# A change to a kernel

A Trainium2 kernel in raw Bass for eight cores. Each change is traced through the code before it is run; then its result is given, and at the end why.

## The inputs

From the reference program:

~~~python
D_MODEL = 1024
BATCH = 1
SEQ = 256
DEPTH = 2
N_A = DEPTH // 2
N_B = DEPTH - N_A
S5_GROUP = 16
S5_WIDTH = D_MODEL
S5_GROUPS = S5_WIDTH // S5_GROUP
S5_STATE = 64
HEAD_DIM = 64
N_HEADS = D_MODEL // HEAD_DIM
N_KV_HEADS = 4
Q_PER_KV = N_HEADS // N_KV_HEADS
WINDOW = 128
ATTN_BLOCK = 128
ROPE_THETA = 10000.0
PEER_HEADS = 8
PEER_KEY_DIM = 128
PEER_HALF = PEER_KEY_DIM // 2
PEER_N_KEYS = 128
PEER_N_EXPERTS = PEER_N_KEYS * PEER_N_KEYS
PEER_TOPK = 16
PEER_TOKEN_BLOCK = 128
N_COND = 6 * DEPTH + 4
RMS_EPS = 1e-6
NEG_INF = -1e30
kernel_name = "yoco_s5_swa_sink_peer_adaln"
_drawn_inputs = setup_inputs
def setup_inputs(seed: int = 0) -> dict:
    key = jax.random.key(seed)
    ks = jax.random.split(key, 32)
    f32 = jnp.float32
    B, S, D = BATCH, SEQ, D_MODEL
    def nrm(k, shape, s):
        return jax.random.normal(k, shape, f32) * s
    G, P, C = S5_GROUPS, S5_STATE, S5_GROUP
    n = jnp.arange(P, dtype=f32)
    return {
        "x": nrm(ks[0], (B, S, D), 1.0),
        "c": nrm(ks[1], (B, D), 1.0),
        "positions": jnp.broadcast_to(jnp.arange(S, dtype=jnp.int32)[None, :], (B, S)),
        "w_cond": nrm(ks[2], (D, N_COND * D), 0.5 * D ** -0.5),
        "b_cond": nrm(ks[3], (N_COND * D,), 0.02),
        "norm_mix": 1.0 + nrm(ks[4], (DEPTH, D), 0.02),
        "norm_ffn": 1.0 + nrm(ks[5], (DEPTH, D), 0.02),
        "s5_w_in": nrm(ks[6], (N_A, D, S5_WIDTH), D ** -0.5),
        "s5_a_re": -0.5 + nrm(ks[7], (N_A, G, P), 0.01),
        "s5_a_im": math.pi * n + nrm(ks[8], (N_A, G, P), 0.01),
        "s5_log_dt": jax.random.uniform(ks[9], (N_A, G), f32, math.log(1e-3), math.log(1e-1)),
        "s5_b_re": nrm(ks[10], (N_A, G, P, C), (2 * C) ** -0.5),
        "s5_b_im": nrm(ks[11], (N_A, G, P, C), (2 * C) ** -0.5),
        "s5_c_re": nrm(ks[12], (N_A, G, C, P), P ** -0.5),
        "s5_c_im": nrm(ks[13], (N_A, G, C, P), P ** -0.5),
        "s5_d": nrm(ks[14], (N_A, G, C), 1.0),
        "s5_w_glu": nrm(ks[15], (N_A, S5_WIDTH, S5_WIDTH), S5_WIDTH ** -0.5),
        "s5_b_glu": nrm(ks[16], (N_A, S5_WIDTH), 0.02),
        "s5_w_out": nrm(ks[17], (N_A, S5_WIDTH, D), S5_WIDTH ** -0.5),
        "kv_norm": 1.0 + nrm(ks[18], (D,), 0.02),
        "w_kv": nrm(ks[19], (D, 2 * N_KV_HEADS * HEAD_DIM), D ** -0.5),
        "attn_w_q": nrm(ks[20], (N_B, D, N_HEADS * HEAD_DIM), D ** -0.5),
        "attn_sinks": nrm(ks[21], (N_B, N_HEADS), 0.5),
        "attn_w_o": nrm(ks[22], (N_B, N_HEADS * HEAD_DIM, D), (N_HEADS * HEAD_DIM) ** -0.5),
        "peer_w_q": nrm(ks[23], (DEPTH, D, PEER_HEADS * PEER_KEY_DIM), D ** -0.5),
        "peer_sub_keys": nrm(ks[24], (DEPTH, PEER_HEADS, 2, PEER_N_KEYS, PEER_HALF), PEER_HALF ** -0.5),
        "peer_u": nrm(ks[25], (DEPTH, PEER_N_EXPERTS, D), D ** -0.5),
        "peer_v": nrm(ks[26], (DEPTH, PEER_N_EXPERTS, D), 1.0),
        "final_norm": 1.0 + nrm(ks[27], (D,), 0.02),
    }
def setup_inputs(seed=0):
    import zlib
    import numpy as np
    out = dict(_drawn_inputs(seed))
    spreads = {}
    factors = {'norm_mix': 3.529,
     's5_a_re': 22.349,
     's5_b_glu': 5.266,
     'kv_norm': 7.239,
     'attn_sinks': 64.0,
     'final_norm': 9.979}
    for name, (base, spread) in spreads.items():
        noise = np.random.default_rng([zlib.crc32(name.encode()), seed]).standard_normal(out[name].shape)
        drawn = base * np.exp(spread * noise) if base else spread * noise
        out[name] = jnp.asarray(drawn.astype(out[name].dtype))
    for name, factor in factors.items():
        out[name] = (out[name] * factor).astype(out[name].dtype)
    return out
~~~

## The kernel

This version passes the check below. Parts that the changes do not touch are left out, as marked.

~~~python
from contextlib import ExitStack
import concourse.bass as bass
from concourse import mybir
import numpy as np
F32 = mybir.dt.float32
I32 = mybir.dt.int32
U32 = mybir.dt.uint32
BF16 = mybir.dt.bfloat16
ALU = mybir.AluOpType
ACT = mybir.ActivationFunctionType
AX = mybir.AxisListType
CORES = 8
P = 128
D = 1024
KC = D // P
T = 256
OWN = T // CORES
HEADS = 8
TOPK = 16
PAIRS = 32
SLOTS = 4
# ... lines 22 to 26 left out
QUAD = P // OWN
SEEN = 5
# ... lines 29 to 34 left out
EXPERT_SLOTS = HEADS * TOPK // QUAD
# ... lines 36 to 40 left out
GATHERS = 13
ORDER = [(_k, _g, _s) for _g in range(SEEN + 1) for _k in "uv" for _s in range(EXPERT_SLOTS)]
GATHER_AT = {which: n for n, which in enumerate(ORDER)}
USED = {}
_count = {"dot": 0, "sum": 0}
for _k in "uv":
    for _g in range(SEEN + 1):
        for _s in range(EXPERT_SLOTS):
# ... lines 49 to 52 left out
CHAIN = [("attn_q", 8), ("w_kv", 4), ("w_o", 8), ("peer_q1", 8)]
CHAIN_AT = {"attn_q": 0, "w_kv": 8, "w_o": 12, "peer_q1": 20}
CHAIN_SLOTS = 8
CHAIN_PLACE = {}
for _name, _slots, _use in (("attn_q", range(8), 1), ("w_kv", range(4), 2), ("w_o", range(4, 8), 2)):
    for _m, _k in enumerate(_slots):
        CHAIN_PLACE[_name, _m] = (_k, _use)
LAST_OF_0 = 2 * SEEN * EXPERT_SLOTS - GATHERS
LATE_ROWS = [("w_o", _m) for _m in range(4, KC)] + [("peer_q1", _m) for _m in range(KC)]
LATE_PLACE = {_which: (LAST_OF_0 + _i) % GATHERS for _i, _which in enumerate(LATE_ROWS)}
COND_GROUPS = [(0, 1), (2, 3, 4), (5, 6, 7), (12, 13), (8, 9, 10), (11, 14, 15)]
PE_COLS = 16
FIRST_COLS = 16
EARLY_COLS = 43
OWN_COLS = 3
COND_SLOTS = OWN_COLS + 4
EARLY_WITH = [0] * 8 + [2, 0, 0, 5, 6, 2, 2, 2, 2, 2, 2] + [1] * 13
GLU_COLS, OUT_COLS, QUERY_COLS = (1, 1, 1, 1, 2, 2, 1, 1), (1, 1, 1, 1, 1, 1, 1, 1), (1, 2, 1, 2, 1, 1, 1, 1)
BEFORE_GLU, BEFORE_QUERY = 12, 3
# ... lines 72 to 77 stand in the diff
        COND_AT[_n] = len(COND_AT)
COND_FIRST = [sum(len(g) for g in COND_GROUPS[:k]) * KC for k in range(len(COND_GROUPS) + 1)]
AT = {_name: sum(_count for _, _count in STREAM[:_i]) for _i, (_name, _) in enumerate(STREAM)}
# ... lines 81 to 83 left out
        self.eng, self.sem, self.n = eng, sem, 0
# ... lines 85 to 87 left out
    def sync(self):
        self.eng.wait_ge(self.sem, self.n)
def build(nc, x_t, own_mask_d, c_col_d, c_row_d, b_cond, norms, ident_d, time_d, w_cond0, w_cond, w_in, w_glu, w_out,
          s5_lam, s5_b, s5_c, s5_d, b_glu, peer_wq0, keys_d, u_tab0, u_tab1, v_tab0, v_tab1,
          w_kv, attn_wq, w_o, peer_wq1, small_d, pos_d, out_t):
    ctx = ExitStack()
    with ctx:
        def sb(name, shape, dt=F32, c=ctx):
            return c.enter_context(nc.sbuf_tensor(name, shape, dt))
        def sem(name):
            return ctx.enter_context(nc.semaphore(name))
# ... lines 99 to 101 left out
        own_mask = sb("own_mask", [P, T])
        cond = sb("cond", [P, P])
        bcond = sb("bcond", [P, P])
        norm_sb = sb("norm_sb", [P, 6, KC])
        gs = sb("gs", [P, 6, KC])
        c_row = sb("c_row", [P, D])
        c_col = sb("c_col", [P, KC])
        cring = sb("cring", [P, OWN_COLS, D])
        eps_sb = sb("eps_sb", [P, 3])
# ... lines 111 to 116 stand in the diff
            n = 1
            for s in shape:
                n *= s
            v = big[:, at:at + n]
            if dt is not None:
                v = v.bitcast(dt)
            if len(shape) == 2:
                return v.rearrange("p (a b) -> p a b", a=shape[0])
            if len(shape) == 3:
                return v.rearrange("p (a b c) -> p a b c", a=shape[0], b=shape[1])
            if len(shape) == 4:
                return v.rearrange("p (a b c d) -> p a b c d", a=shape[0], b=shape[1], c=shape[2])
            return v
# ... lines 130 to 133 left out
        cond0 = [area(at, D) for at in (26624, 27648, 28672, 29696, 16384, 17408)]
# ... lines 135 to 137 left out
        b_wide = [area(at, 2, PAIRS, 32) for at in (14336, 12288)]
# ... lines 139 to 142 left out
        cond_rows = area(30720, 2, 512)
# ... lines 144 to 148 left out
        gathered = area(2560, GATHERS, D)
# ... lines 150 to 155 left out
        h_tok = area(20480, 2, D)
        spread = area(22528, 2, EXPERT_SLOTS, OWN)
        y_tok = area(24576, D)
# ... lines 159 to 170 left out
        id_f = area(r_at + 448, EXPERT_SLOTS)
        ids = area(r_at + 900, 3, EXPERT_SLOTS, dt=U32)
        gate = area(r_at + 740, 2, 2, TOPK)
        act_sum = area(r_at + 804, 2, EXPERT_SLOTS)
# ... lines 175 to 186 left out
        angle = area(32064, 5, 3, 32)
        rsin, rcos = angle[:, 3], angle[:, 4]
        h_kv = area(0, KC, P)
# ... lines 190 to 195 stand in the diff
        tt = sb("tt", [P, STEPS_N], c=s5_mem)
        sm = sb("sm", [P, 78, PAIRS], c=s5_mem)
        prod = sb("prod", [P, 2, 1024], c=s5_mem)
# ... lines 199 to 205 stand in the diff
        part = [prod[:, k].rearrange(half_of, c=2, a=PAIRS) for k in range(2)]
        by_cos, by_sin = (prod[:, k, 0:512].rearrange(half_of, c=4, a=2) for k in range(2))
        turned, state = wz[:, 0], wz[:, 1]
# ... lines 209 to 213 left out
        NORM_MEM = [([squares[:, 0], squares[:, 1]], norm0[:, 0], norm0[:, 1])] + \
            [([sq[:, 0:4], sq[:, 4:8]], std, rstd)] * 4
        late = ExitStack()
        cond_late = sb("cond_late", [P, COND_SLOTS - OWN_COLS, D], c=late)
        chain_late = sb("chain_late", [P, 4, D], c=late)
        late.close()
        cond_slot = [cring[:, k] for k in range(OWN_COLS)] + [cond_late[:, k] for k in range(COND_SLOTS - OWN_COLS)]
        chain_slot = [ring[:, k].rearrange("p a b -> p (a b)") for k in range(SLOTS)] + \
            [chain_late[:, k] for k in range(CHAIN_SLOTS - SLOTS)]
        sb("late_rest", [P, 8 * D])
        late = ExitStack()
        sb("below_scan_cols", [P, 128], c=late)
        scan_cols = sb("scan_cols", [P, 2, D], c=late)
        late.close()
        EARLY_AGAIN = 11
        act_gelu = sb("act_gelu", [P, 2, EXPERT_SLOTS])
        kT = sb("kT", [P, 4, KEYS_N])
        vN = sb("vN", [P, 2, 256])
        h_own = sb("h_own", [P, KC, OWN])
        q_own = sb("q_own", [P, KC, OWN])
# ... lines 234 to 241 stand in the diff
        upper = ctx.enter_context(nc.psum_tensor("upper", [P, 2, 512], F32))
        bank = [lower[:, 0], lower[:, 1], *(inner[:, q] for q in range(4)), upper[:, 0], upper[:, 1]]
        s_const = sem("s_const")
# ... lines 245 to 259 left out
        s_cdone = sem("s_cdone")
# ... lines 261 to 312 left out
        s_cond = [sem(f"s_cond{i}") for i in range(COND_SLOTS)]
        s_chain = [sem(f"s_chain{i}") for i in range(CHAIN_SLOTS)]
        s_late = sem("s_late")
        s_used = sem("s_used")
# ... lines 317 to 342 left out
        s_oev = sem("s_oev")
        s_hf = sem("s_hf")
        s_pqtok = sem("s_pqtok")
# ... lines 346 to 351 stand in the diff
            [(gathered[:, k], (s_pulse, KC)) for k in range(5)] + [(gathered[:, k], (s_y, KC)) for k in range(5, 9)] + \
            [(gathered[:, k], (s_cdone, 7)) for k in range(9, 11)]
        TOGETHER = 7
        s_early_first = sem("s_early_first")
        s_early = [s_early_first] * TOGETHER + [sem(f"s_early{i}") for i in range(TOGETHER, len(early_place))]
        SOURCE = {"w_in": w_in, "w_glu": w_glu, "w_out": w_out, "peer_q0": peer_wq0,
                  "w_kv": w_kv, "attn_q": attn_wq, "w_o": w_o, "peer_q1": peer_wq1}
        U_TAB, V_TAB = (u_tab0, u_tab1), (v_tab0, v_tab1)
        MIX0, FFN0, KVN, MIX1, FFN1, FINAL = range(6)
        SCALE = [1, 4, 13, 7, 10, 15]
        SHIFT = [0, 3, 12, 6, 9, 14]
        def vec(n, ch):
            return cond[:, COND_AT[n] * KC + ch:COND_AT[n] * KC + ch + 1]
        def done(name):
            return s_used, CHAIN_AT[name] + dict(CHAIN)[name]
        def summed(g):
            return s_vsum, USED["v", g, EXPERT_SLOTS - 1][1]
        def vec8(n, width):
            return cond[:, COND_AT[n] * KC:COND_AT[n] * KC + KC].unsqueeze(2).broadcast_to([P, KC, width])
        def window(g):
            a = T - OWN * (g % SEEN + 1)
# ... lines 373 to 384 stand in the diff
            sp.dma_start(lam[:], s5_lam).then_inc(s_lam, 16)
            sp.dma_start(c_col[:], c_col_d).then_inc(s_ccol, 16)
            sp.dma_start(xT[:], x_t).then_inc(s_const, 16)
            sp.dma_start(own_mask[:], own_mask_d).then_inc(s_const, 16)
            sp.dma_start(small, small_d).then_inc(s_small, 16)
            sp.dma_start(pos_i, pos_d).then_inc(s_small, 16)
            def load_first(i):
                if i >= len(cond0):
                    sp.wait_ge(s_cpe, i - len(cond0) + 1)
                sp.dma_start(cond0[i % len(cond0)], w_cond0[i]).then_inc(s_c0[i % len(cond0)], 16)
            for i in range(16):
                load_first(i)
            def load_block(n):
                if n >= SLOTS:
                    sp.wait_ge(s_plain, n - SLOTS + 1)
                name, m = BLOCKS[n]
                sp.dma_start(ring[:, n % SLOTS].rearrange("p a b -> p (a b)"), SOURCE[name][m])\
                    .then_inc(s_slot[n % SLOTS], 16)
            def load_early(i):
                k, use = early_at(i)
                if use > 1:
                    sp.wait_ge(s_cdone, i - EARLY_AGAIN + 1 + FIRST_COLS - PE_COLS)
                elif early_place[k][1]:
                    sp.wait_ge(*early_place[k][1])
                sp.dma_start(early_place[k][0], w_cond[i]).then_inc(s_early[k], 16)
# ... lines 410 to 414 left out
            for n in range(SLOTS, len(BLOCKS)):
                if n == AT["peer_q0"]:
                    sp.wait_ge(s_plain, AT["w_out"])
                    sp.dma_start(KEYS, keys_d[0]).then_inc(s_keys, 16)
                load_block(n)
                for _ in range(EARLY_WITH[n]):
                    load_early(early)
# ... lines 422 to 433 stand in the diff
                    sp.wait_ge(s_used, k + 1)
                sp.dma_start(chain_slot[k], SOURCE[name][m]).then_inc(s_chain[k], 16)
            def load_late(i):
                name, m = LATE_ROWS[i]
                by, count = USED[ORDER[LAST_OF_0 + i]]
                sp.wait_ge({"dot": s_dot, "sum": s_vsum}[by], count)
                sp.dma_start(gathered[:, LATE_PLACE[name, m]], SOURCE[name][m]).then_inc(s_late, 16)
            column = EARLY_COLS
            def load_columns(n):
                nonlocal column
                for _ in range(n):
                    load_column(column)
                    column += 1
# ... lines 447 to 449 left out
            sp.wait_ge(s_cdone, OWN_COLS + FIRST_COLS - PE_COLS)
            load_columns(OWN_COLS)
            for m in range(SLOTS):
                sp.wait_ge(s_plain, len(BLOCKS) - SLOTS + m + 1)
                load_chain("attn_q", m)
            sp.wait_ge(s_plain, len(BLOCKS))
            load_rows("attn_q", range(SLOTS, 8))
            load_columns(PHASE_COLS[1] - OWN_COLS)
            load_columns(PHASE_COLS[2])
            load_columns(PHASE_COLS[3])
            sp.wait_ge(s_sc, SEEN)
            sp.dma_start(KEYS, keys_d[1]).then_inc(s_keys, 16)
# ... lines 462 to 471 stand in the diff
        @block.gpsimd
        def _(pool):
# ... lines 474 to 477 left out
            nc.gpsimd.memset(c_pad[:], 0.0).then_inc(s_ones, 1)
            nc.gpsimd.memset(halves[:], 0.0).then_inc(s_ones, 1)
            pool.wait_ge(s_ones, 6)
            nc.gpsimd.memset(halves[0:64, 0:1], 1.0).then_inc(s_ones, 1)
            pool.wait_ge(s_ones, 7)
            nc.gpsimd.memset(halves[64:P, 1:2], 1.0).then_inc(s_ones, 1)
# ... lines 484 to 492 left out
            for n, (table, g, s) in enumerate(ORDER):
                if table == "u" and s % TOPK == 0:
                    pool.wait_ge(s_ids, 2 * g + s // TOPK + 1)
                if n >= GATHERS:
                    by, count = USED[ORDER[n - GATHERS]]
                    pool.wait_ge(used[by], count)
# ... lines 499 to 503 left out
        def _(act):
# ... lines 505 to 512 left out
            nc.scalar.activation(c_pad[:, :, 0], c_col[:], ACT.Silu).then_inc(s_silu, 1)
# ... lines 514 to 519 left out
            for dst, src in ((bcond[:], b_cond), (norm_sb[:], norms), (ident[:], ident_d)):
# ... lines 521 to 528 left out
            def root(k):
                act.wait_ge(s_ms, k + 1)
                width = T if k == 0 else KEYS_N
                nc.scalar.activation(NORM_MEM[k][1][:, 0:width], bank[6][:, 0:width], ACT.Sqrt, scale=1.0 / D,
# ... lines 533 to 538 left out
            def evacuate(m):
                act.wait_ge(s_plain, m + 1)
                nc.scalar.copy(uT[:, m].rearrange("p i k -> p k i"),
# ... lines 542 to 547 left out
            def into_out(i):
                for m in range(4):
                    act.wait_ge(s_into, 4 * i + m + 1)
                    nc.scalar.copy(into_state[:, i, 2 * m:2 * m + 2].rearrange("p a b c -> p (a b c)"), bank[m][:, :])\
                        .then_inc(s_intoev, 1)
            def row_out(n):
                act.wait_ge(s_cpe, 8 * n + 8)
                nc.scalar.copy(cond_rows[:, n], bank[4 + n][:, :]).then_inc(s_rows, 1)
            def c_out(k):
                act.wait_ge(s_cset, k)
                src = (c_part if k % 2 else part[0])
                for g in range(2):
                    rows = slice(64 * g, 64 * g + 64)
                    nc.scalar.copy(c_wide[rows, k, :, :, 16 * g:16 * g + 16], src[rows]).then_inc(s_cwide, 1)
            def decay_of(ch):
                if ch >= 2:
                    act.wait_ge(s_scan, ch - 1)
                nc.scalar.copy(decay[:, ch % 2, :, 1:STEPS_N],
# ... lines 566 to 568 left out
            for half in range(2):
                nc.scalar.activation(NORM_MEM[0][0][half], xT[:, half * 4:half * 4 + 4], ACT.Square)\
# ... lines 571 to 594 left out
            for g in range(2):
                rows = slice(64 * g, 64 * g + 64)
                nc.scalar.copy(c_wide[rows, 0, 0, :, 16 * g:16 * g + 16], c_in[rows, 0]).then_inc(s_cwide, 1)
# ... lines 598 to 612 left out
            for half in range(2):
                nc.scalar.copy(direct[:, 4 * half:4 * half + 4].rearrange("p a b c -> p (a b c)"), bank[6 + half][:, :])\
# ... lines 615 to 629 left out
            for m in range(8):
                act.wait_ge(s_plain, AT["peer_q0"] + m + 1)
                nc.scalar.copy(qT[:, m, SEE], bank[m % 2][:, 0:KEYS_N]).then_inc(s_q0, 1)
            def scores_out(g):
                act.wait_ge(*((s_hf, 1) if g == SEEN else (s_hfull, KC)))
                nc.scalar.copy(sq_part.rearrange("p a (q t) -> p a q t", q=QUAD),
                               hT[:, :, window(g)].unsqueeze(2).broadcast_to([P, KC, QUAD, OWN])).then_inc(s_hrep, 1)
                act.wait_ge(s_sc, g + 1)
                nc.scalar.copy(SC[g % 2].rearrange("p a b c -> p (a b c)"), bank[SCORE_BANK][:, :]).then_inc(s_scev, 1)
                act.wait_ge(s_ht, g + 1)
                if g >= 2:
                    act.wait_ge(s_dot, EXPERT_SLOTS * (g - 1))
                for half in range(2):
                    nc.scalar.copy(h_tok[:, g % 2, half * 512:half * 512 + 512], bank[TOK_BANKS[half]][:, :])\
# ... lines 644 to 647 left out
            def gelu_experts(g):
                act.wait_ge(s_dot, EXPERT_SLOTS * (g + 1))
                nc.scalar.activation(act_gelu[:, g % 2], act_sum[:, g % 2], ACT.Gelu_apprx_tanh).then_inc(s_egelu, 1)
            def tokens_out(n, banks, ready, count):
                act.wait_ge(ready, count)
                if n:
                    act.wait_ge(s_yt, n)
                for half in range(1 if n >= SEEN - 1 else 2):
                    nc.scalar.copy(y_tok[:, half * 512:half * 512 + 512], bank[banks[half]][:, :]).then_inc(s_ytok, 1)
            def part_norm(n, width):
                nc.scalar.activation(warm[:], eps_sb[:, 2:3], ACT.Sqrt)
                act.wait_ge(s_pms, n + 1)
                nc.scalar.activation(std_part[:, 0:width], bank[TURN_BANK][:, 0:width], ACT.Sqrt, scale=1.0 / D,
                                     bias=eps_sb[:, 2:3]).then_inc(s_pstd, 1)
            def values_out(part, width, ready, src):
                act.wait_ge(*ready)
                nc.scalar.copy(vN[0:width, part], bank[src][0:width, 256:512]).then_inc(s_vtok, 1)
            def keys_out(part, width):
# ... lines 666 to 671 stand in the diff
            for g in range(SEEN):
                if g == 3:
                    act.wait_ge(*done("attn_q"))
                    for half in range(2):
                        nc.scalar.copy(y_tok[:, half * 512:half * 512 + 512], bank[SUM_BANKS[half]][:, :]).then_inc(s_qparts, 1)
# ... lines 677 to 694 left out
                if g == 3:
                    act.wait_ge(s_qt, 1)
                    nc.scalar.copy(q_own[:].rearrange("p a t -> p (a t)"), bank[TURN_BANK][:, 0:KC * OWN])\
                        .then_inc(s_qtev, 1)
                if g < SEEN - 1:
                    tokens_out(g, SUM_BANKS, *summed(g))
            tokens_out(SEEN - 1, SUM_BANKS, *summed(SEEN - 1))
            part_norm(2, OWN)
            act.wait_ge(*done("w_kv"))
            nc.scalar.copy(y_tok[:, 0:512], bank[KV_BANK][:, :]).then_inc(s_kvparts, 1)
# ... lines 705 to 710 left out
            nc.scalar.activation(esink, esink, ACT.Exp).then_inc(s_p, 1)
            act.wait_ge(s_pt, 1)
            nc.scalar.copy(pT[0].rearrange("p a b -> p (a b)"), bank[0][:, :]).then_inc(s_ptev, 1)
# ... lines 714 to 726 stand in the diff
        @block.vector
        def _(dve):
            v = nc.vector
            st = Steps(dve, s_dve)
            def do(ins):
                st.add(ins)
                st.sync()
            def cond_column(col, blk):
                v.scalar_tensor_tensor(blk, blk, 1.0, c_row[:], ALU.mult, ALU.mult, accum_out=cond[:, col:col + 1])\
                    .then_inc(s_cdone, 1)
            early = 0
            def early_columns(n):
                nonlocal early
                for _ in range(n):
                    k, use = early_at(early)
                    dve.wait_ge(s_early[k], 16 * TOGETHER if k < TOGETHER else 16 * use)
                    cond_column(early + FIRST_COLS, early_place[k][0])
                    early += 1
            def cond_bias(group):
                dve.wait_ge(s_cdone, COND_FIRST[group + 1] - PE_COLS)
                cols = slice(COND_FIRST[group], COND_FIRST[group + 1])
                do(v.tensor_tensor(cond[:, cols], cond[:, cols], bcond[:, cols], ALU.add))
            def scales(which):
                at = COND_AT[SCALE[which]] * KC
                st.add(v.scalar_tensor_tensor(gs[:, which], cond[:, at:at + KC], 1.0, norm_sb[:, which], ALU.add, ALU.mult))
            def inverse_root(k):
                _, root_k, rstd_k = NORM_MEM[k]
# ... lines 754 to 941 left out
            dve.wait_ge(s_cdone, 24 - PE_COLS)
# ... lines 943 to 946 left out
            dve.wait_ge(s_cdone, 40 - PE_COLS)
# ... lines 948 to 998 left out
            def dots(g, meanwhile=None):
                dve.wait_ge(s_htok, 2 * g + 2)
                for s in range(EXPERT_SLOTS):
                    n = GATHER_AT["u", g, s]
                    k = n % GATHERS
                    dve.wait_ge(s_got[k], 16 * (n // GATHERS + 1))
                    count = USED["u", g, s][1]
                    if count > 2:
                        dve.wait_ge(s_dot, count - 2)
                    v.scalar_tensor_tensor(dump[count % 2], gathered[:, k], 1.0, h_tok[:, g % 2], ALU.mult, ALU.mult,
                                           accum_out=act_sum[:, g % 2, s:s + 1]).then_inc(s_dot, 1)
                    if meanwhile is not None:
                        meanwhile(s)
# ... lines 1012 to 1018 left out
            def half_out(n, banks, ready, count):
                dve.wait_ge(ready, count)
                dve.wait_ge(s_yt, n)
                v.tensor_copy(y_tok[:, 512:1024], bank[banks[1]][:, :]).then_inc(s_ytok, 1)
            def x_update(n, toks, which):
                dve.wait_ge(s_yt, n + 1)
                do(v.tensor_tensor(x_add, bank[TURN_BANK][:, 0:KC * OWN].rearrange("p (a t) -> p a t", a=KC),
                                   vec8(which, OWN), ALU.mult))
                v.tensor_tensor(xT[:, :, toks], xT[:, :, toks], x_add, ALU.add).then_inc(s_xup, 1)
            def late_column(i):
                slot, arrived, count = late_place(i)
                dve.wait_ge(arrived, count)
                cond_column(i + FIRST_COLS, slot)
# ... lines 1032 to 1036 left out
            def part_root(n, toks, width):
                dve.wait_ge(s_pstd, n + 1)
                do(v.reciprocal(rstd_part[:, 0:width], std_part[:, 0:width]))
                do(v.tensor_tensor(sq_part[:, :, 0:width], xT[:, :, toks],
                                   rstd_part[:, 0:width].unsqueeze(1).broadcast_to([P, KC, width]), ALU.mult))
# ... lines 1042 to 1069 left out
            column = EARLY_COLS
            def late_columns(n):
                nonlocal column
                for _ in range(n):
                    late_column(column)
                    column += 1
# ... lines 1076 to 1088 left out
            def queries_turned():
                dve.wait_ge(s_qown, 1)
                dve.wait_ge(s_rtrig, 2)
                for half in range(2):
                    if half:
                        dve.wait_ge(s_qrot, 2)
                    rotated(bank[TOK_BANKS[half]][0:OWN, :], 8, OWN, 2,
                            [(q_tok[0:OWN, half * 512:half * 512 + 512].rearrange("p (a b) -> p a b", a=8), s_qrot)])
# ... lines 1097 to 1112 left out
            for g in range(SEEN):
                dots(g, beside(g))
# ... lines 1115 to 1118 left out
                if g + 1 < SEEN:
                    route(g + 1)
                    late_columns(PHASE_COLS[g])
                if g == 0:
                    dve.wait_ge(s_cdone, 48 - PE_COLS)
                    do(v.tensor_tensor(cond[:, 40:48], cond[:, 40:48], bcond[:, 40:48], ALU.add))
                if g == 1:
                    dve.wait_ge(s_cdone, 64 - PE_COLS)
                    do(v.tensor_tensor(cond[:, 48:64], cond[:, 48:64], bcond[:, 48:64], ALU.add))
                    scales(MIX1)
                    st.sync()
                if g == 2:
                    part_root(0, window(SEEN), OWN)
                    part_modulate(MIX1, h_own[:], OWN, s_hq)
                if g == 3:
                    cond_bias(3)
# ... lines 1135 to 1149 stand in the diff
                st.add(v.scalar_tensor_tensor(
                    probs[:, 2 * half:2 * half + 2], bank[6 + half][:, 0:2 * KEYS_N].rearrange("p (a b) -> p a b", a=2),
                    0.125, masks.unsqueeze(1).broadcast_to([P, 2, KEYS_N]), ALU.mult, ALU.add))
# ... lines 1153 to 1157 left out
            v.tensor_tensor(esink, sinks, rowm, ALU.subtract).then_inc(s_sm, 1)
            dve.wait_ge(s_p, 5)
            do(v.tensor_tensor(rsum, rsum, esink, ALU.add))
# ... lines 1161 to 1188 stand in the diff
            x_update(SEEN + 1, window(SEEN), 11)
            part_squares(window(SEEN), OWN, SEEN + 2)
            part_root(4, window(SEEN), OWN)
            part_modulate(FINAL, h_own[:], OWN, s_final)
        @block.tensor
        def _(pe):
            mm = nc.tensor.matmul
            def arrived(name, m):
                n = AT[name] + m
                pe.wait_ge(s_slot[n % 4], 16 * (n // 4 + 1))
            def product(name, m, src, chunk):
                arrived(name, m)
                for kc in range(KC):
                    if m == 0:
                        pe.wait_ge(chunk, kc + 1)
                    last = mm(bank[m % 2][:, 0:KEYS_N], ring[:, (AT[name] + m) % 4, kc], src[:, kc],
                              start=kc == 0, stop=kc == KC - 1)
                last.then_inc(s_plain, 1)
            def sum_squares(k, ch):
# ... lines 1208 to 1210 left out
                last = mm(bank[6][:, 0:width], ones[:], src[:, 0:width], start=ch == 0, stop=ch == KC - 1)
# ... lines 1212 to 1215 left out
            def first_block(i):
                n, kc = i // KC, i % KC
                pe.wait_ge(s_c0[i % len(cond0)], 16 * (i // len(cond0) + 1))
                for half in range(2):
                    at = 32 * (kc % 2 + 2 * half)
                    last = mm(bank[4 + n][at:at + 32, :], c_pad[:, kc], cond0[i % len(cond0)][:, half * 512:half * 512 + 512],
                              start=kc < 2, stop=kc >= KC - 2)
                last.then_inc(s_cpe, 1)
            def first_vector(n):
                pe.wait_ge(s_rows, n + 1)
                for c in range(4):
                    last = mm(bank[7][:, n * KC + c:n * KC + c + 5:4], cond_rows[:, n, c * P:c * P + P], halves[:],
# ... lines 1228 to 1257 left out
            def w_in_product(m):
                arrived("w_in", m)
                if m >= 2:
                    pe.wait_ge(s_evac, m - 1)
                for kc in range(KC):
                    if m == 0:
                        pe.wait_ge(s_h, kc + 1)
                    last = mm(bank[m % 2][:, 0:T], ring[:, m % 4, kc], h0[:, kc], start=kc == 0, stop=kc == KC - 1)
                last.then_inc(s_plain, 1)
            def pulses(ch):
# ... lines 1268 to 1270 left out
                for c in range(2):
                    for i in range(STEP):
                        for q in range(4):
                            rows = slice(32 * q, 32 * q + 32)
                            last = mm(bank[2 + q][:, c * STEPS_N:c * STEPS_N + STEPS_N], into_state[rows, i, ch, c],
                                      uT[rows, ch, i], start=i == 0, stop=i == STEP - 1)
                last.then_inc(s_pulse, 1)
            def direct_kernels():
                pe.wait_ge(s_cwide, 4 + 2 * STEP)
                for ch in range(KC):
                    at = (ch % 4) * P
                    for c in range(2):
                        for q in range(4):
                            rows = slice(32 * q, 32 * q + 32)
                            last = mm(bank[6 + ch // 4][rows, at:at + P], b_wide[1][:, c, 4 * ch + q],
                                      c_wide[:, 0:STEP, c, 4 * ch + q], start=c == 0, stop=c == 1)
                last.then_inc(s_direct, 1)
            def outputs(ch):
# ... lines 1289 to 1294 left out
                for s in range(STEP):
                    cols = slice(s * OUT_N, s * OUT_N + OUT_N)
                    for c in range(2):
                        for q in range(4):
                            mm(out[32 * q:32 * q + 32, cols], c_wide[:, s + 1, c, 4 * ch + q], seen_state[ch % 2][:, c, q],
# ... lines 1300 to 1335 left out
            def head_scores(g, h):
# ... lines 1337 to 1341 left out
                return mm(bank[SCORE_BANK][OWN * q:OWN * q + OWN, (h % 2) * 2 * P:(h % 2) * 2 * P + 2 * P],
# ... lines 1343 to 1349 left out
            def scores(g):
# ... lines 1351 to 1358 left out
                for ch in range(KC):
                    last = mm(bank[TOK_BANKS[ch // 4]][:, (ch % 4) * P:(ch % 4) * P + P],
                              sq_part[:, ch], ident[:], start=True, stop=True)
                last.then_inc(s_ht, 1)
            def expert_sum(g, meanwhile=None):
# ... lines 1364 to 1366 left out
                for s in range(EXPERT_SLOTS):
# ... lines 1368 to 1371 left out
                    for half in range(2):
                        done = mm(bank[SUM_BANKS[half]][part, :], spread[:, g % 2, s],
                                  gathered[:, k, half * 512:half * 512 + 512],
                                  start=s < QUAD, stop=s >= EXPERT_SLOTS - QUAD)
                    done.then_inc(s_vsum, 1)
# ... lines 1377 to 1383 left out
            def turn_parts(src, dst, last_signal):
                for ch in range(KC):
                    last = mm(dst[:, ch * OWN:ch * OWN + OWN], src[:, ch * P:ch * P + P], select, start=True, stop=True)
                last.then_inc(last_signal, 1)
            def turn_sum(n):
# ... lines 1389 to 1393 left out
                turn_parts(y_tok, bank[TURN_BANK], s_yt)
            def part_squares(n, width):
                pe.wait_ge(s_psq, n + 1)
                mm(bank[TURN_BANK][:, 0:width], ones[:], sq_sum[:, 0:width], start=True, stop=True).then_inc(s_pms, 1)
            def chain_rows(name, m):
                k, use = CHAIN_PLACE[name, m]
                pe.wait_ge(s_chain[k], 16 * use)
                return chain_slot[k]
            def keys_values(part, width):
                pe.wait_ge(s_hkv, part + 1)
                for m in range(4):
                    rows = chain_rows("w_kv", m)
                    for i in range(2):
                        last = mm(bank[KV_BANK][0:width, :], h_kv[:, 2 * m + i, 0:width], rows[:, i * 512:i * 512 + 512],
                                  start=m == 0 and i == 0, stop=m == 3 and i == 1)
                last.then_inc(s_kv, 1)
            def own_keys_values():
                pe.wait_ge(s_hkv, 2)
                for m in range(4):
                    rows = chain_rows("w_kv", m)
                    for i in range(2):
                        n = 2 * m + i
                        at = OWN * (n % QUAD)
                        last = mm(bank[KV_BANK][at:at + OWN, :], h_kv[:, n, 0:OWN], rows[:, i * 512:i * 512 + 512],
                                  start=n < QUAD, stop=n >= KC - QUAD)
                    last.then_inc(s_used, 1)
                pe.wait_ge(s_kvparts, 1)
                mm(bank[KT_BANK][0:OWN, :], select, y_tok[:, 0:512], start=True, stop=True).then_inc(s_kvown, 1)
# ... lines 1422 to 1429 left out
            def group_of(n, half):
                at = OWN * ((n + 2 * half) % QUAD)
                return slice(at, at + OWN)
            def own_parts(name, lhs, banks):
                for m in range(KC):
                    if (name, m) in LATE_PLACE:
                        pe.wait_ge(s_late, 16 * len(LATE_ROWS))
                        rows = gathered[:, LATE_PLACE[name, m]]
                    else:
                        rows = chain_rows(name, m)
                    for half in range(2):
# ... lines 1441 to 1446 stand in the diff
            def beside(g):
                def meanwhile(s):
                    if s == 2 and g + 2 < SEEN:
# ... lines 1450 to 1453 left out
                    if s == 16 and g == 3:
                        pe.wait_ge(s_qrot, 4)
                        pe.wait_ge(s_xup, 3)
                        turn(q_tok, bank[TURN_BANK], s_qt)
                return meanwhile
            for g in range(SEEN):
                expert_sum(g, beside(g))
                turn_sum(g)
                if g == 2:
                    pe.wait_ge(s_hq, 1)
                    own_parts("attn_q", h_own, SUM_BANKS)
                    pe.wait_ge(s_qparts, 2)
                    pe.wait_ge(s_htok, 2 * SEEN)
                    for half in range(2):
                        last = mm(bank[TOK_BANKS[half]][0:OWN, :], select, y_tok[:, half * 512:half * 512 + 512],
# ... lines 1469 to 1480 left out
            for kv in range(4):
                for r in range(2):
                    rows = slice(64 * r, 64 * r + 64)
                    last = mm(bank[SUM_BANKS[kv // 2]][rows, (kv % 2) * KEYS_N:(kv % 2) * KEYS_N + KEYS_N],
# ... lines 1485 to 1490 stand in the diff
                nc.tensor.transpose(bank[0][:, kv * P:kv * P + P], probs[:, kv, 0:P], ident[:])
                last = nc.tensor.transpose(bank[1][0:OWN, kv * P:kv * P + P], probs[:, kv, P:KEYS_N], ident[:])
            last.then_inc(s_pt, 1)
            pe.wait_ge(s_ptev, 2)
            for kv in range(4):
                for r in range(2):
                    out = bank[SCORE_BANK][64 * r:64 * r + 64, kv * 64:kv * 64 + 64]
                    cols = slice(64 * r, 64 * r + 64)
                    mm(out, vN[:, 0, kv * 64:kv * 64 + 64], pT[0][:, kv, cols], start=True, stop=False)
# ... lines 1500 to 1515 stand in the diff
_INS = ["x_t", "own_mask_d", "c_col_d", "c_row_d", "b_cond", "norms", "ident_d", "time_d", "w_cond0", "w_cond", "w_in",
        "w_glu", "w_out", "s5_lam", "s5_b", "s5_c", "s5_d", "b_glu", "peer_wq0", "keys_d", "u_tab0", "u_tab1", "v_tab0",
        "v_tab1", "w_kv", "attn_wq", "w_o", "peer_wq1", "small_d", "pos_d"]
def lay_out_core(core, x, positions, attn_sinks):
    f = np.float32
    n = OWN * (core + 1)
    x_win = np.zeros((T, D), f)
# ... lines 1523 to 1537 left out
    by_row = attn_sinks[0].reshape(4, 2, 2).transpose(2, 1, 0).reshape(4, 4)
# ... lines 1539 to 1544 left out
    return {
        "x_t": np.ascontiguousarray(x_win.T.reshape(KC, P, T).transpose(1, 0, 2)),
        "own_mask_d": np.ascontiguousarray(np.broadcast_to((np.arange(T) >= T - n).astype(f), (P, T))),
# ... lines 1548 to 1550 left out
def lay_out(c, w_cond, b_cond, norm_mix, norm_ffn, s5_w_in, s5_a_re, s5_a_im, s5_log_dt,
            s5_b_re, s5_b_im, s5_c_re, s5_c_im, s5_d, s5_w_glu, s5_b_glu, s5_w_out, kv_norm, w_kv, attn_w_q,
            attn_w_o, peer_w_q, peer_sub_keys, peer_u, peer_v, final_norm):
    f = np.float32
    def blocks(w):
        n = w.shape[-1] // P
        return np.ascontiguousarray(w.reshape(KC, P, n, P).transpose(2, 1, 0, 3)).reshape(n, P, D)
    def cols(v):
        return np.ascontiguousarray(v.reshape(-1, P).T)
    def pair(a):
        return a.reshape(PAIRS, 2, 64).transpose(1, 2, 0).reshape(P, PAIRS)
    def by_state(a):
        return a.reshape(PAIRS, 2, 64, 16).transpose(1, 2, 0, 3).reshape(P, PAIRS, 16)
    keys = np.zeros((2, 2, 64, HEADS, 2, P), f)
    for half in range(2):
        keys[:, half, :, :, half, :] = peer_sub_keys[:, :, half].transpose(0, 3, 1, 2)
    order = list(COND_AT)
    cond_rows = w_cond.T.reshape(16, KC, P, D)[order].reshape(P, P, D)
    log_dt = np.broadcast_to(s5_log_dt[0][:, None], (64, 64))
    return {
        "c_col_d": cols(c[0]),
        "c_row_d": np.ascontiguousarray(np.broadcast_to(c[0], (P, D))),
        "b_cond": np.ascontiguousarray(cols(b_cond).reshape(P, 16, KC)[:, order].reshape(P, P)),
        "norms": np.ascontiguousarray(np.stack([cols(v) for v in (norm_mix[0], norm_ffn[0], kv_norm, norm_mix[1],
# ... lines 1575 to 1582 stand in the diff
        "s5_c": np.ascontiguousarray(np.stack([by_state(s5_c_re[0].transpose(0, 2, 1)),
                                               by_state(s5_c_im[0].transpose(0, 2, 1))], axis=1)),
        "s5_d": cols(s5_d[0].reshape(-1)), "b_glu": cols(s5_b_glu[0]),
        "peer_wq0": blocks(peer_w_q[0]), "peer_wq1": np.ascontiguousarray(peer_w_q[1].reshape(KC, P, D)),
        "keys_d": keys.reshape(2, P, HEADS, 2 * P),
        "u_tab0": np.ascontiguousarray(peer_u[0]), "u_tab1": np.ascontiguousarray(peer_u[1]),
        "v_tab0": np.ascontiguousarray(peer_v[0]), "v_tab1": np.ascontiguousarray(peer_v[1]),
        "w_kv": np.ascontiguousarray(w_kv.reshape(4, 2, P, 512).transpose(0, 2, 1, 3)).reshape(4, P, D),
        "attn_wq": np.ascontiguousarray(attn_w_q[0].reshape(KC, P, D)),
        "w_o": np.ascontiguousarray(attn_w_o[0].reshape(KC, P, D)),
    }
def kernel(**inputs):
# ... lines 1595 to 1606 left out
    got = [r.results[core]["out_t"].transpose(2, 1, 0).reshape(OWN, D) for core in range(CORES)]
    return np.concatenate(got).reshape(1, T, D)
~~~

## The check

Each version is built for the chip and then run in the instruction-level simulator with its race detector on. The run must end, and the outputs must be finite and agree with the reference within bounds. A version can fail by a data race, a semaphore race, a deadlock, NaN or inf, wrong values, a read of memory that it has not written, or a refusal by the build. The simulator fills memory that was never written with NaN and refuses most reads of bytes that still belong to an earlier tile. The race detector takes semaphore waits and drains, with what follows from them, as order. Queue order serves between TensorE's matmuls and transposes, except in the row-tile case below; on another engine it does not order a compute instruction's write after an earlier compute instruction's read, whatever the distance. It also counts as data races, when nothing orders them, two engines on one PSUM bank and 32-partition quadrant, reads included; two matmuls from different row tiles of one tiling mode into one bank and quadrant; and two Pool instructions in which different Q7 cores both read or both write the same 16 partitions, the cores being counted from each operand's start partition. A wait on an engine's compute instruction covers its earlier compute instructions. Most reads of SBUF or PSUM bytes last written under another tensor's name are refused, padding included.

## Change 1, to the kernel above

~~~diff
--- before.py
+++ after.py
@@ -72,6 +72,8 @@
 assert sum(GLU_COLS + OUT_COLS + QUERY_COLS) + BEFORE_GLU + BEFORE_QUERY == EARLY_COLS
 assert sum(EARLY_WITH) == EARLY_COLS - OWN_COLS - 2
 PHASE_COLS = (0, 5, 8, 8, 4)
+LAST_ROWS = 3 * KC
+LAST_BANK = (4, 0, 1)
 COND_AT = {}
 for _group in COND_GROUPS:
     for _n in _group:
@@ -111,6 +113,7 @@
         bglu = sb("bglu", [P, KC])
         warm = sb("warm", [P, 1])
         halves = sb("halves", [P, 2])
+        c_pad = sb("c_pad", [P, KC, 32])
         big = sb("big", [P, 32768])
         ring = sb("ring", [P, SLOTS, KC, P])
         def area(at, *shape, dt=None):
@@ -190,6 +193,7 @@
         k_rot = area(1024, 4, 2, 64)
         rope_t = area(1536, 2, 512)
         q_tok = area(0, D)
+        last_rows = area(1024, 3, 512)
         s5_mem = ExitStack()
         lam = sb("lam", [P, 3, PAIRS], c=s5_mem)
         dcol = sb("dcol", [P, KC], c=s5_mem)
@@ -199,7 +203,6 @@
         wz = sb("wz", [P, 2, 2, 256], c=s5_mem)
         out_mem = sb("out_mem", [P, 4, 320], c=s5_mem)
         decay = sb("decay", [P, 2, 4, STEPS_N], c=s5_mem)
-        c_pad = sb("c_pad", [P, KC, 32], c=s5_mem)
         norm0 = sb("norm0", [P, 2, T], c=s5_mem)
         s5_mem.close()
         half_of = "p (c a b) -> p c a b"
@@ -234,8 +237,7 @@
         probs = sb("probs", [P, 4, KEYS_N])
         pT = [sb("pT_before", [P, 4, P])[:], area(15872, 4, P)]
         dump = [pT[0].rearrange("p a b -> p (a b)").bitcast(BF16), pT[1].rearrange("p a b -> p (a b)").bitcast(BF16)]
-        std_part = sb("std_part", [P, P])
-        rstd_part = sb("rstd_part", [P, P])
+        std_part, rstd_part = own_mask[:, 0:P], own_mask[:, P:2 * P]
         rowm, nrowm, rsum, esink = (area(32008 + 4 * k, 4) for k in range(4))
         lower = ctx.enter_context(nc.psum_tensor("lower", [P, 2, 512], F32))
         inner = ctx.enter_context(nc.psum_tensor("inner", [P, 4, 512], F32))
@@ -346,6 +348,9 @@
         s_pqt = sem("s_pqt")
         s_pqev = sem("s_pqev")
         s_final = sem("s_final")
+        s_lpe = sem("s_lpe")
+        s_lrow = sem("s_lrow")
+        s_lvec = sem("s_lvec")
         s_out = sem("s_out")
         early_place = [(cring[:, k], None) for k in range(OWN_COLS)] + [(scan_cols[:, k], None) for k in range(2)] + \
             [(area(at, D), (s_direct, 1)) for at in (12288, 13312)] + \
@@ -373,12 +378,17 @@
             return slice(a, a + OWN)
         KEY_BANKS = (1, 2)
         KV_BANK, KT_BANK, SCORE_BANK, TURN_BANK, TOK_BANKS, SUM_BANKS = 0, 1, 2, 3, (4, 5), (6, 7)
+        COLUMNS_N = P - FIRST_COLS - LAST_ROWS
         def late_place(i):
-            j = i - (P - FIRST_COLS - CHAIN_SLOTS)
-            if j >= 0:
-                return chain_slot[j], s_chain[j], 16 * 3
             k = (i - EARLY_COLS) % COND_SLOTS
             return cond_slot[k], s_cond[k], 16 * ((i - EARLY_COLS) // COND_SLOTS + 1)
+        def last_place(n):
+            if n < COND_SLOTS:
+                return late_place(COLUMNS_N + n)
+            if n < COND_SLOTS + CHAIN_SLOTS:
+                k = n - COND_SLOTS
+                return chain_slot[k], s_chain[k], 16 * 3
+            return late_place(COLUMNS_N + n - CHAIN_SLOTS)
         block = ctx.enter_context(nc.Block())
         @block.sync
         def _(sp):
@@ -422,12 +432,19 @@
                     early += 1
             def load_column(i):
                 slot, arrived, _ = late_place(i)
-                if i >= P - FIRST_COLS - CHAIN_SLOTS:
-                    j = i - (P - FIRST_COLS - CHAIN_SLOTS)
-                    sp.wait_ge(s_used, CHAIN_AT["w_kv"] + j + 1 if j < 4 else CHAIN_AT["w_o"] + j - 4 + 1)
-                elif i - EARLY_COLS >= COND_SLOTS:
+                if i - EARLY_COLS >= COND_SLOTS:
                     sp.wait_ge(s_cdone, i - COND_SLOTS + 1 + FIRST_COLS - PE_COLS)
                 sp.dma_start(slot, w_cond[i]).then_inc(arrived, 16)
+            def load_last(n):
+                slot, arrived, _ = last_place(n)
+                j = n - COND_SLOTS
+                if j < 0:
+                    sp.wait_ge(s_cdone, COLUMNS_N + j + 1 + FIRST_COLS - PE_COLS)
+                elif j < CHAIN_SLOTS:
+                    sp.wait_ge(s_used, CHAIN_AT["w_kv"] + j + 1 if j < 4 else CHAIN_AT["w_o"] + j - 4 + 1)
+                else:
+                    sp.wait_ge(s_lpe, j - CHAIN_SLOTS + 1 if j < CHAIN_SLOTS + COND_SLOTS else n - COND_SLOTS + 1)
+                sp.dma_start(slot, w_cond0[PE_COLS + n]).then_inc(arrived, 16)
             def load_chain(name, m):
                 k, _ = CHAIN_PLACE[name, m]
                 if name != "attn_q":
@@ -462,10 +479,13 @@
             load_rows("w_kv", range(4))
             load_columns(PHASE_COLS[4])
             load_rows("w_o", range(4))
-            load_columns(12)
+            load_columns(COLUMNS_N - column)
+            for n in range(COND_SLOTS):
+                load_last(n)
             for i in range(len(LATE_ROWS)):
                 load_late(i)
-            load_columns(32)
+            for n in range(COND_SLOTS, LAST_ROWS):
+                load_last(n)
             sp.wait_ge(s_final, 1)
             sp.dma_start(out_t, h_own[:]).then_inc(s_out, 16)
             sp.wait_ge(s_out, 16)
@@ -666,6 +686,9 @@
                 act.wait_ge(s_kt, part + 1)
                 nc.scalar.copy(kT[:, :, part * P:part * P + width],
                                bank[KEY_BANKS[part]][:, 0:4 * width].rearrange("p (a b) -> p a b", a=4)).then_inc(s_ktev, 1)
+            def last_row_out(n):
+                act.wait_ge(s_lpe, KC * n + KC)
+                nc.scalar.copy(last_rows[:, n], bank[LAST_BANK[n]][:, :]).then_inc(s_lrow, 1)
             scores_out(0)
             exp_gates(0)
             scores_out(1)
@@ -714,13 +737,16 @@
             nc.scalar.copy(pT[1][0:OWN].rearrange("p a b -> p (a b)"), bank[1][0:OWN, :]).then_inc(s_ptev, 1)
             act.wait_ge(s_o, 1)
             nc.scalar.copy(h_own[:], bank[2][:, 0:KC * OWN].rearrange("p (a t) -> p a t", a=KC)).then_inc(s_oev, 1)
-            tokens_out(SEEN, TOK_BANKS, *done("w_o"))
+            tokens_out(SEEN, SUM_BANKS, *done("w_o"))
             part_norm(3, OWN)
+            last_row_out(0)
             act.wait_ge(*done("peer_q1"))
             for half in range(2):
                 nc.scalar.copy(q_tok[:, half * 512:half * 512 + 512], bank[half][:, :]).then_inc(s_pqtok, 1)
             scores_out(SEEN)
             exp_gates(SEEN)
+            last_row_out(1)
+            last_row_out(2)
             gelu_experts(SEEN)
             tokens_out(SEEN + 1, SUM_BANKS, *summed(SEEN))
             part_norm(4, OWN)
@@ -1135,15 +1161,16 @@
                     scales(KVN)
                     st.sync()
             late_columns(PHASE_COLS[SEEN - 1])
-            late_columns(3)
-            late_columns(3)
+            late_columns(COLUMNS_N - column)
+            cond_bias(4)
+            scales(FFN1)
+            st.sync()
             half_out(SEEN - 1, SUM_BANKS, *summed(SEEN - 1))
             x_update(SEEN - 1, window(SEEN - 1), 5)
             part_squares(window(SEEN - 1), OWN, SEEN)
             part_root(2, window(SEEN - 1), OWN)
             dve.wait_ge(s_kv, 1)
             part_modulate(KVN, h_kv[:, :, 0:OWN], OWN, s_hkv)
-            late_columns(6)
             keys_turned(1, OWN, (s_kvown, 1), KT_BANK)
             for half in range(2):
                 dve.wait_ge(s_s, half + 1)
@@ -1161,28 +1188,20 @@
             do(v.reciprocal(rsum, rsum))
             v.tensor_tensor(probs[:], probs[:], rsum.unsqueeze(2).broadcast_to([P, 4, KEYS_N]), ALU.mult)\
                 .then_inc(s_pn, 1)
-            late_columns(5)
-            late_columns(3)
-            cond_bias(4)
-            scales(FFN1)
-            st.sync()
-            late_columns(5)
-            half_out(SEEN, TOK_BANKS, *done("w_o"))
+            half_out(SEEN, SUM_BANKS, *done("w_o"))
             x_update(SEEN, window(SEEN), 8)
             part_squares(window(SEEN), OWN, SEEN + 1)
             part_root(3, window(SEEN), OWN)
             part_modulate(FFN1, hT[:, :, window(SEEN)], OWN, s_hf)
-            late_columns(4)
             dve.wait_ge(s_pqt, 1)
             v.tensor_copy(qT[:, :, window(SEEN)], bank[TURN_BANK][:, 0:KC * OWN].rearrange("p (a t) -> p a t", a=KC))\
                 .then_inc(s_pqev, 1)
-            late_columns(1)
             route(SEEN)
-            dots(SEEN, lambda s: late_columns(s % 4 // 3 if s >= 16 else 0))
+            dots(SEEN)
             weigh(SEEN)
-            for a in range(0, EXPERT_SLOTS, 8):
-                late_columns((2, 3, 3, 2)[a // 8])
-            cond_bias(5)
+            dve.wait_ge(s_lvec, 3)
+            do(v.tensor_tensor(cond[:, P - LAST_ROWS:P], bank[TURN_BANK][:, 256:256 + LAST_ROWS], bcond[:, P - LAST_ROWS:P],
+                               ALU.add))
             scales(FINAL)
             st.sync()
             half_out(SEEN + 1, SUM_BANKS, *summed(SEEN))
@@ -1441,6 +1460,25 @@
                         last = mm(bank[banks[half]][group_of(m, half), :], lhs[:, m], rows[:, half * 512:half * 512 + 512],
                                   start=m < QUAD, stop=m >= KC - QUAD)
                     last.then_inc(s_used, 1)
+            last_n = 0
+            def last_blocks(count):
+                nonlocal last_n
+                for _ in range(count):
+                    slot, arrived, uses = last_place(last_n)
+                    pe.wait_ge(arrived, uses)
+                    kc = last_n % KC
+                    for half in range(2):
+                        at = 32 * (kc % 2 + 2 * half)
+                        done = mm(bank[LAST_BANK[last_n // KC]][at:at + 32, :], c_pad[:, kc], slot[:, half * 512:half * 512 + 512],
+                                  start=kc < 2, stop=kc >= KC - 2)
+                    done.then_inc(s_lpe, 1)
+                    last_n += 1
+            def last_vector(n):
+                pe.wait_ge(s_lrow, n + 1)
+                for c in range(4):
+                    done = mm(bank[TURN_BANK][:, 256 + n * KC + c:256 + n * KC + c + 5:4], last_rows[:, n, c * P:c * P + P],
+                              halves[:], start=True, stop=True)
+                done.then_inc(s_lvec, 1)
             pe.wait_ge(s_hfull, KC)
             scores(0)
             scores(1)
@@ -1485,6 +1523,7 @@
                               q_own[rows, 2 * kv:2 * kv + 2], kT[rows, kv], start=True, stop=True)
                 if kv % 2:
                     last.then_inc(s_s, 1)
+            last_blocks(5)
             pe.wait_ge(s_pn, 1)
             pe.wait_ge(s_vtok, 2)
             for kv in range(4):
@@ -1500,16 +1539,22 @@
                     last = mm(out, vN[0:OWN, 1, kv * 64:kv * 64 + 64], pT[1][0:OWN, kv, cols], start=False, stop=True)
             last.then_inc(s_o, 1)
             pe.wait_ge(s_oev, 1)
-            own_parts("w_o", h_own, TOK_BANKS)
+            own_parts("w_o", h_own, SUM_BANKS)
             turn_sum(SEEN)
+            last_blocks(1)
             part_squares(3, OWN)
+            last_blocks(2)
             pe.wait_ge(s_hf, 1)
             own_parts("peer_q1", hT[:, :, window(SEEN)], (0, 1))
             pe.wait_ge(s_pqtok, 2)
             turn_parts(q_tok, bank[TURN_BANK], s_pqt)
             pe.wait_ge(s_pqev, 1)
             pe.wait_ge(s_keys, 32)
+            pe.wait_ge(s_lrow, 1)
             scores(SEEN)
+            last_blocks(LAST_ROWS - KC)
+            for n in range(3):
+                last_vector(n)
             expert_sum(SEEN)
             turn_sum(SEEN + 1)
             part_squares(4, OWN)
@@ -1575,8 +1620,8 @@
                                                                  norm_ffn[1], final_norm)], axis=1)),
         "ident_d": np.eye(P, dtype=f),
         "time_d": np.ascontiguousarray(np.broadcast_to(np.arange(STEPS_N, dtype=f), (P, STEPS_N))),
-        "w_cond0": np.ascontiguousarray(w_cond.reshape(KC, P, 16, D)[:, :, 0:2].transpose(2, 0, 1, 3)).reshape(16, P, D),
-        "w_cond": np.ascontiguousarray(cond_rows[FIRST_COLS:]),
+        "w_cond0": np.ascontiguousarray(w_cond.reshape(KC, P, 16, D)[:, :, [0, 1, 11, 14, 15]].transpose(2, 0, 1, 3)).reshape(40, P, D),
+        "w_cond": np.ascontiguousarray(cond_rows[FIRST_COLS:P - LAST_ROWS]),
         "w_in": blocks(s5_w_in[0]), "w_glu": blocks(s5_w_glu[0]), "w_out": blocks(s5_w_out[0]),
         "s5_lam": np.ascontiguousarray(np.stack([pair(s5_a_re[0]), pair(s5_a_im[0]), pair(log_dt)], axis=1)),
         "s5_b": np.ascontiguousarray(np.stack([by_state(s5_b_re[0]), by_state(s5_b_im[0])], axis=1)),
~~~

### Trace

Step 1. Hunks in order.
- Constants: `LAST_ROWS` = 24, `LAST_BANK` = (4, 0, 1).
- `c_pad` (1 KiB a partition) moves from `s5_mem` to the permanent tensors.
- `last_rows = area(1024, 3, 512)`, words 1024 to 2560 of `big`.
- `std_part` and `rstd_part` become halves of `own_mask`.
- New semaphores `s_lpe`, `s_lrow`, `s_lvec`.
- `COLUMNS_N` = 128-16-24 = 88; `late_place` loses its chain branch; `last_place` is new.
- SP: `load_column` simplified, `load_last` new, tail reordered.
- ACT: `last_row_out` three times; `w_o` result taken from banks 6, 7.
- DVE: all late columns before `half_out(SEEN - 1)`; the last 24 columns come from bank 3.
- PE: `last_blocks`, `last_vector`; `w_o` into `SUM_BANKS`.
- Host: `w_cond0` has 40 blocks, `w_cond` 88.

Step 2. Space. The permanent part gains 8*32*4 = 1024 bytes and loses 2*512 = 1024: net zero. Within `s5_mem` only `norm0`, which follows `c_pad`, moves, 1 KiB down. `lam` to `decay` keep their offsets, and `scan_cols` overlays what it did. Does `norm0` now meet something live? `chain_late` is loaded after `sp.wait_ge(s_plain, len(BLOCKS))`, and `norm0` belongs to the first norm, before the S5 products. No trouble there.

Step 3. Is `c_pad` still whole at the end? The memset and `nc.scalar.activation(c_pad[:, :, 0], ...)` are its only printed writers. In `s5_mem` it would lie under the late overlay; now nothing overlays it. `halves` was permanent already.

Step 4. Does `own_mask` survive as scratch? The DMA fills it under `s_const`; its readers are in omitted lines. `std_part` is first written in `part_norm(0)`, after `s_pms`, which needs `s_psq`, set by DVE late in the first expert layer. DVE mask reads of the S5 phase are ordered before that. A later mask read cannot be excluded from the printed lines, but none shows. The bytes keep the name `own_mask`, so no foreign-name read arises.

Step 5. Late column counts. SP loads 3, 2, 8, 8, 4 columns from 43: `column` = 68. `load_columns(COLUMNS_N - column)` gives 20, to 87, the last row of the 88-row `w_cond`. DVE runs 0, 5, 8, 8, 4, then also 20. Column i waits on `s_cdone` for i-6, the previous user of its slot. The `w_o` rows loaded before wait only for `attn_q` uses up to 8, met in g == 2. DVE therefore gets its 20 columns without needing anything later. `cond_bias(4)` waits for 104-16 = 88 increments, exactly all of them.

Step 6. `load_last` slots.
- n=0: `late_place(88)`, k = 45%7 = 3, target 16*7. It waits `s_cdone` 88-7+1 = 82, and column 81 was the last in slot 3. n=6 waits 88.
- n=7 to 14: chain slots 0 to 7, target 48, the third use of each. Waits 9..12 and 13..16 match `w_kv` and the first four `w_o` rows; earlier `w_kv` reads in `keys_values` precede in PE order.
- n=15: `late_place(95)`, 52%7 = 3, target 16*8; it waits `s_lpe` 1, set by n=0.
- n=21: waits 7, n=6's use.
- n=22: `late_place(102)`, 59%7 = 3, target 16*9; waits 16, n=15's use. n=23 waits 17.
One DMA per slot semaphore is outstanding at a time, so no wait can be met by another's increments.

Step 7. Can the order hang? PE's `last_blocks(5)` needs n=0..4, which SP issues after the 20 columns; DVE does these before its attention work, with no need of PE there. `w_o` then needs the 12 late rows, which wait only on expert uses up to g=4. n=5 and 6 are loaded before those rows. n=7 needs `s_used` 9, long met. The 16 blocks after `scores(SEEN)` need `s_used` up to 16 and `s_lpe` up to 17; PE passes 8 before, and 9 to 17 follow as it consumes. n=15 to 21 need at most 7. ACT reaches `last_row_out(1)` after `exp_gates(SEEN)`, which hangs on `route`, not on PE's later work. `last_vector` then frees `expert_sum(SEEN)`, whose delayed v gathers do not hold back DVE's u `dots`. DVE waits `s_lvec` only after `weigh`. No cycle appears.

Step 8. Bank 4 during blocks 0 to 7. Earlier readers are ACT's `h_tok` copies, covered by `pe.wait_ge(s_htok, 2 * SEEN)`, and DVE's `queries_turned`, covered by `pe.wait_ge(s_qrot, 4)`. Its former `w_o` use moved to banks 6 and 7. ACT reads it after `s_lpe` 8, and `scores(SEEN)` writes it only after `pe.wait_ge(s_lrow, 1)`.

Step 9. Banks 6 and 7 for `w_o`. DVE's last reads of attention scores come before `s_pn`; PE waits on that. The 64-row-tile score matmuls are complete by then as well. `tokens_out` and `half_out` read banks 6 and 7 after `s_used` 20, and both were changed to `SUM_BANKS`. Reuse by `expert_sum(SEEN)` follows `turn_sum(SEEN)` and much else that depends on those copies.

Step 10. Banks 0 and 1 for blocks 8 to 23: `peer_q1` leaves them after `s_pqtok` 2, which PE waits for. They are next touched by `last_row_out(1)` and `(2)` after 16 and 24.

Step 11. Bank 3, columns 256 to 279. Before `last_vector`, DVE's query copy is finished by `s_pqev`. DVE reads 24 columns after `s_lvec` 3. Could `turn_sum(SEEN + 1)` write bank 3 during that read? DVE's `half_out(SEEN + 1)` comes after the synchronised `do(...)`, and it supplies the second half of `y_tok` that `turn_sum` turns. Its wait line is omitted, but without it `y_tok` itself would race, unchanged code included.

Step 12. Bits and partial rows. Per bank, kc=0 writes quadrants 0 and 2 with `start`, kc=1 quadrants 1 and 3. The Trainium skill's PSUM page says the clear covers the bank on the written quadrants, so the four groups stay separate. All 128 rows are written before ACT copies the bank. In `last_vector` every `start=True` clears bits, not data, and each column is written once, so the repeated clears lose nothing.

Step 13. `last_rows` overlays `k_rot` and `rope_t`. The first write waits on `s_lpe` 8; PE got there past `s_pn`, so DVE's rotations and PE's key turns are over. `q_tok`, at 0 to 1024, and `gathered`, from 2560, are clear of it. Other areas there are in omitted lines.

Step 14. Values. Block 16+n of `w_cond0` follows [0, 1, 11, 14, 15], so n//8 selects 11, 14, 15, as `COND_AT` places 13 to 15. Columns c and c+4 take halves 0 and 1, as in `first_vector`. The add to `bcond[:, 104:128]` has one PSUM input, legal on VectorE. `x_update(SEEN + 1, ..., 11)` and `scales(FINAL)` follow it.

Step 15. Weighing. No fault was met. The riskiest new access is the bank 4 accumulation spread over attention and `w_o`; it is closed by `pe.wait_ge(s_lrow, 1)` and the move of `w_o` to `SUM_BANKS`. What remains open is an unseen late use of `own_mask` or of words 1024 to 2560. The forecast is a pass.

Verdict before the run: it passes the check (chance of passing: 82 in 100).

### Result

The version passed the check. It also gave the right result on a Trainium2 chip.

## Why change 1 passed

A near version failed with a data race:

~~~text
RaceCondition: Single-core race (core 0)
WRITE(cond_late) without proper synchronization with prior op WRITE(cond_late) that updates s_cond3 to 128, but this WRITE only waited on s_cond3 >= 112. Both are SDMA packets (numbered per (queue, engine) ring, over the whole run, in the order their producers registered them): prior is packets on HWDGE queue of SP (qSPDynamicHW) engines 0,1,2,3,4,5,6,7,8,9,10,11,12,13,14,15 (#187 on engine 0); current is packets on HWDGE queue of SP (qSPDynamicHW) engines 0,1,2,3,4,5,6,7,8,9,10,11,12,13,14,15 (#194 on engine 0): same ring (engine 0), but no packet from #187 up to (not including) #194 carries  [cut]
[cut]
~~~

From that version to this one:

~~~diff
--- before.py
+++ after.py
@@ -444,5 +444,5 @@
                     sp.wait_ge(s_used, CHAIN_AT["w_kv"] + j + 1 if j < 4 else CHAIN_AT["w_o"] + j - 4 + 1)
                 else:
-                    sp.wait_ge(s_lpe, j - CHAIN_SLOTS + 1)
+                    sp.wait_ge(s_lpe, j - CHAIN_SLOTS + 1 if j < CHAIN_SLOTS + COND_SLOTS else n - COND_SLOTS + 1)
                 sp.dma_start(slot, w_cond0[PE_COLS + n]).then_inc(arrived, 16)
             def load_chain(name, m):
~~~

The place most easily broken is the third round over the `cond` slots in `load_last`. In `late_place`, the last users of slot 3 are n=0 (`late_place(88)`, `s_cond3` to 112), n=15 (`late_place(95)`, to 128) and n=22 (`late_place(102)`, to 144). n=22 must wait until the PE has used n=15's block, that is `s_lpe` 16, because n=15's use is the sixteenth increment by `done.then_inc(s_lpe, 1)`. The line gives that: for n=22, j=15 equals CHAIN_SLOTS + COND_SLOTS, so it takes `n - COND_SLOTS + 1` = 16; n=23 takes 17.

The near version had `j - CHAIN_SLOTS + 1` throughout, which gives 8 and 9. `s_lpe` 8 shows only that n=0 to 7 were used, so `s_cond3` is known to be 112, not 128. The message says exactly that: a write to `cond_late` against a prior write that takes `s_cond3` to 128, with only 112 waited on. The pair is thus n=15 and n=22. For n=15 to 21 the old expression is right (1 to 7), since their slots were last used by n=0 to 6.

The rule is in the Trainium skill's DMA page: two DMAs on one queue are not ordered, and only the full completion count, reached here through the PE's wait and its `s_lpe` increment, orders them. Whether the near version corrupts data on a chip was not run.

The trace in hindsight. The forecast was right. Step 6 decided it: it recounted n=15 (slot 3, 16*8 = 128, wait 1), n=22 (16*9 = 144, wait 16) and n=23 (wait 17), which are the numbers the near version's message turns on. Step 15 named bank 4 as the riskiest access rather than this slot reuse, though step 6 had closed it. Steps 4, 11 and 13 rested partly on left-out lines: a late use of `own_mask`, the `y_tok` wait in `turn_sum`, other areas at words 1024 to 2560. The pass settles those for the simulator, and the chip run gave the right result.

To carry over. When a loader runs more rounds over a slot ring and another set of slots is interleaved, compute the reuse wait separately for each round, with the first index of every round. The wait must cover the consumer of that slot's immediately preceding load, not an earlier one.
